# A change to a kernel

A Trainium2 kernel in raw Bass. Each change is traced through the code before it is run; then its result is given, and at the end why.

## The inputs

From the reference program:

~~~python
D_MODEL = 1024
BATCH = 1
SEQ = 1024
DEPTH = 1
RWKV_HEAD = 64
D_RWKV = D_MODEL // 2
N_RWKV_HEADS = D_RWKV // RWKV_HEAD
DECAY_LORA = 64
AAA_LORA = 64
GATE_LORA = 160
LN_X_EPS = 64e-5
D_CONV = D_MODEL // 2
CONV_WIDTH = 3
N_MEM = 256
N_XHEADS = 4
XHEAD_DIM = D_MODEL // N_XHEADS
D_FF = 4 * D_MODEL
RMS_EPS = 1e-6
SPLITS = (D_RWKV, D_RWKV, D_RWKV, DECAY_LORA, AAA_LORA, GATE_LORA,
          D_CONV, D_CONV, D_CONV,
          D_MODEL, D_MODEL)
D_IN = sum(SPLITS)
RWKV_COLS = 3 * D_RWKV + DECAY_LORA + AAA_LORA + GATE_LORA
CHUNK = 64
SB_BLOCK = 128
EPS = 1e-6
DN_HEADS = 4
DN_DK = 128
DN_DV = 128
DN_CONV = 4
SB_HEADS = 8
SB_DH = 64
DN_WIDTH = DN_HEADS * DN_DV
SB_WIDTH = SB_HEADS * SB_DH
N_BRANCH = 2
A_QKV1 = 2 * DN_HEADS * DN_DK + DN_WIDTH
A_Z1 = A_QKV1 + DN_WIDTH
A_B1 = A_Z1 + DN_HEADS
A_A1 = A_B1 + DN_HEADS
B_QKV1 = A_A1 + 3 * SB_WIDTH
B_Z1 = B_QKV1 + SB_WIDTH
G1 = B_Z1 + N_BRANCH * D_MODEL
PROJ_WIDTH = G1
_drawn_inputs = setup_inputs
def setup_inputs(seed=0):
    out = dict(first_inputs(seed))
    for name, value in second_inputs(seed + 1).items():
        if name != "x":
            out[name + "_2"] = value
    return out
def setup_inputs(seed=0):
    import zlib
    import numpy as np
    out = dict(_drawn_inputs(seed))
    spreads = {}
    factors = {'b_gate': 8.0,
     'w_lora_w': 8.0,
     'a0': 5.452,
     'k_k': 3.851,
     'k_a': 3.616,
     'ln_x_w': 3.795,
     'ln_x_b': 8.0,
     'norm_xattn': 8.0,
     'norm_mem': 6.83,
     'norm_gain_2': 4.627,
     'b_gate_2': 8.0,
     'dn_out_gain_2': 8.0,
     'sb_q_gain_2': 8.0,
     'sb_k_gain_2': 8.0}
    for name, (base, spread) in spreads.items():
        noise = np.random.default_rng([zlib.crc32(name.encode()), seed]).standard_normal(out[name].shape)
        drawn = base * np.exp(spread * noise) if base else spread * noise
        out[name] = __import__('jax').numpy.asarray(drawn.astype(out[name].dtype))
    for name, factor in factors.items():
        out[name] = (out[name] * factor).astype(out[name].dtype)
    return out
~~~

## The kernel

This version passes the check below. Parts that the changes do not touch are left out, as marked.

~~~python
from contextlib import ExitStack
import concourse.bass as bass
from concourse import mybir
F32 = mybir.dt.float32
F32R = mybir.dt.float32r
ALU = mybir.AluOpType
ACT = mybir.ActivationFunctionType
AX_X = mybir.AxisListType.X
P = 128
SEQ = 1024
HALF = 512
D = 1024
KT = D // P
# ... lines 14 to 30 left out
def wait(eng, sem, value):
    if not (isinstance(value, int) and value <= 0):
        eng.wait_ge(sem, value)
def apart(c, eng):
    eng.sem_inc(c.passed, 1)
class Steps:
    def __init__(self, sem):
        self.sem, self.total, self.shift = sem, 0, 0
    def mark(self, ins):
        ins.then_inc(self.sem, 1)
        self.total += 1
        return self.total + self.shift
    def wait(self, eng, value=None):
        wait(eng, self.sem, self.total + self.shift if value is None else value)
# ... lines 45 to 56 left out
def first(i):
# ... lines 58 to 60 left out
class Weights:
# ... lines 62 to 65 left out
        self.slots = 3 if self.per % 3 == 0 else 2
# ... lines 67 to 81 left out
        c, s, src = self.core, self.slot(u), self.sources[u](i)
# ... lines 83 to 135 left out
    def multiply_early(self, pe, parts, hi, lo, before, banks=None):
# ... lines 137 to 174 left out
    def subtract(self, eng, beside=None):
# ... lines 176 to 185 left out
    def ready(self, pe, i, u):
        pe.wait_ge(self.core.w_split, self.t0 + i * self.per + (u + 1))
    def done(self, eng, i, u):
        eng.wait_ge(self.core.tile_done, self.t0 + i * self.per + (u + 1))
    def multiply(self, pe, u, out, hi, lo, kts=range(KT), offset=0, width=HALF, before=None, half=0):
# ... lines 191 to 201 left out
class LateNorm:
    def __init__(self, c, name, weights, dst, gain=None):
        self.c, self.name, self.weights, self.dst = c, name, weights, dst
        self.gain = (lambda k: vec(c, gain, k)) if gain else (lambda k: c.both_gains[:, k:k + 1])
# ... lines 206 to 209 left out
        self.rounded, self.split, self.squared, self.added = (self.c.sem(f"{self.name}_{n}")
                                                              for n in ("rounded", "split", "squared", "added"))
        self.totalled, self.summed, self.made = (self.c.sem(f"{self.name}_{n}") for n in ("totalled", "summed", "made"))
    def round(self, act, k):
        c = self.c
        act.activation(self.dst[0][:, k], c.x[:, k], ACT.Copy, scale=self.gain(k)).then_inc(self.rounded, 1)
# ... lines 216 to 222 left out
    def dve_rest(self, dve, k):
        c = self.c
        hi, lo = self.dst
# ... lines 226 to 240 left out
    def act_root(self, act):
        act.wait_ge(self.summed, 1)
        act.activation(self.factor[:], self.c.ps[:, 4:6].rearrange("p b n -> p (b n)"), ACT.Sqrt, bias=self.c.eps[:, 0:1],
                       scale=1.0 / D).then_inc(self.made, 1)
# ... lines 245 to 285 left out
    def sem(name):
        c.stage_sems.append(ctx.enter_context(nc.semaphore(name)))
        return c.stage_sems[-1]
    c.sem = sem
    c.x = sb("x_t", [P, KT, SEQ])
    c.h_base = (nc.sbuf_base + 31) // 32 * 32
    c.h_hi = sb("h_hi", [P, KT, SEQ], F32R)
    c.h_lo = sb("h_lo", [P, KT, SEQ], F32R)
    c.w_raw = sb("w_raw", [P, 3, KT, P])
    c.w_base = (nc.sbuf_base + 31) // 32 * 32
# ... lines 296 to 312 left out
    c.ps = ctx.enter_context(nc.psum_tensor("ps", [P, 8, HALF], F32))
# ... lines 314 to 327 left out
def at(c, off, name, shape, dt=F32):
    return c.nc.alloc_sbuf_tensor_at(name, shape, dt, offset=(c.aux_base + 31) // 32 * 32 + off)
def at_h(c, off, name, shape, dt=F32):
    return c.nc.alloc_sbuf_tensor_at(name, shape, dt, offset=c.h_base + off)
# ... lines 332 to 339 left out
def add_product(c, name, weights, src, late=None):
# ... lines 341 to 393 left out
def tile_of(src, first=0):
    view = src.rearrange("(k p) n -> p k n", p=P)
    return lambda i, step=1, off=0: view[:, :, bass.ds(i * (step * P) + (first + off * P), P)]
class LastProjection:
    def __init__(self, c, w, merged):
        self.c, self.w, self.merged = c, w, merged
        raw = c.w_raw[:].rearrange("p s k n -> p s (k n)")
        self.raw = [raw[:, s] for s in range(2)]
        flat = [buf[:].rearrange("p s k n -> p s (k n)") for buf in (c.w_hi, c.w_lo)]
        self.hi, self.lo = ([part[:, k] for k in range(2)] for part in flat)
# ... lines 404 to 408 left out
        self.rounded, self.split, self.done, self.taken = (c.sem(f"last_{n}") for n in ("rounded", "split", "done", "taken"))
        self.stored, self.x_in = ([c.sem(f"last_{n}{t}") for t in range(TILES)] for n in ("stored", "x_in"))
    def fetch(self, sp, k):
        wait(sp, self.split, k - 1)
        sp.dma_start(self.raw[k % 2], self.w[k * P:(k + 1) * P, :]).then_inc(self.loaded[k % 2], 16)
# ... lines 414 to 416 left out
    def split_row(self, pool, k):
        c = self.c
        pool.wait_ge(self.loaded[k % 2], 16 * (k // 2 + 1))
        pool.tensor_tensor(self.hi[k], self.raw[k % 2], c.ones[:, 0:1].broadcast_to([P, D]), ALU.mult).then_inc(self.rounded, 1)
        pool.wait_ge(self.rounded, k + 1)
        pool.tensor_tensor(self.lo[k], self.raw[k % 2], self.hi[k].bitcast(F32), ALU.subtract).then_inc(self.split, 1)
# ... lines 423 to 430 left out
        cut = slice(half * HALF, (half + 1) * HALF)
# ... lines 432 to 443 left out
    def run(self, out):
        c = self.c
        with c.nc.Block() as block:
# ... lines 447 to 473 left out
            def _(pe):
                for k in range(2, KT):
                    pe.wait_ge(self.split, k + 1)
                    for t in range(TILES):
                        last = self.products(pe, 0, k, t)
                        if k == KT - 1:
                            last.then_inc(self.done, 1)
                for t in range(TILES):
# ... lines 482 to 484 left out
                    last.then_inc(self.done, 1)
            @block.vector
            def _(dve):
                for n in range(2 * TILES):
                    t = n % TILES
                    dve.wait_ge(self.done, n + 1)
                    dve.wait_ge(self.x_in[t], 16 * (n // TILES + 1))
                    dve.tensor_tensor(self.out[t][:], self.out[t][:], c.ps[:, t], ALU.add).then_inc(self.taken, 1)
# ... lines 493 to 503 stand in the diff
        self.down = d["w_down"][0].rearrange("(k p) n -> p k n", p=P)
# ... lines 505 to 552 stand in the diff
            sp.wait_ge(self.pooled, self.released(unit - RAW))
        into, sem = c.w_raw[:, unit % RAW], self.loaded[unit % RAW]
        if unit < KT:
            sp.dma_start(into, self.xo(unit)).then_inc(sem, 16)
            return
        g, m = divmod(unit - KT, 8)
        if m < 4:
            sp.dma_start(into, self.up(4 * g + m)).then_inc(sem, 16)
        else:
            part = self.down[:, HK * g:HK * (g + 1), 2 * P * (m - 4):2 * P * (m - 3)]
            sp.dma_start(into.rearrange("p k n -> p (k n)").rearrange("p (k n) -> p k n", k=HK), part).then_inc(sem, 16)
    def load_first(self, sp):
        for unit in range(RAW):
# ... lines 566 to 624 stand in the diff
                before(k)
            for w, a in ((w_hi, hi), (w_hi, lo), (w_lo, hi)):
                last = pe.matmul(out, w[:, k], a(k), start=start and k == 0 and w is w_hi and a is hi,
# ... lines 628 to 637 stand in the diff
                if before:
                    before(at_k)
                for w, a in ((w_hi, hi), (w_hi, lo), (w_lo, hi)):
                    for h, bank in enumerate(banks):
                        last = pe.matmul(ps[:, bank], w[:, j], a[:, at_k, h * HALF:(h + 1) * HALF],
                                         start=at_k == 0 and w is w_hi and a is hi, stop=at_k == KT - 1 and w is w_lo)
            last.then_inc(self.used, 1)
    def multiply_early(self, pe, parts, hi, lo, before, banks=None):
        self.plain_tile(pe, 0, range(2), hi, lo, before)
class MlpNorm(LateNorm):
    def __init__(self, c, aux):
        self.c, self.name = c, "norm_mlp"
        self.gain = lambda k: vec(c, "norm_mlp", k)
        self.factor = c.nc.alloc_sbuf_tensor_at("norm_mlp_factor", [P, SEQ], F32, offset=c.w_base + 4096 * RING)
# ... lines 652 to 654 left out
        self.squared, self.added, self.totalled = (c.sem(f"norm_mlp_{n}") for n in ("squared", "added", "totalled"))
        self.columned, self.inverted, self.spread, self.kept = (
            c.sem(f"norm_mlp_{n}") for n in ("columned", "inverted", "spread", "kept"))
        self.bank = 7
# ... lines 659 to 665 left out
    def dve_invert(self, dve):
        dve.wait_ge(self.columned, 1)
        dve.tensor_scalar(self.columns[:], self.c.ps[:, self.bank, 0:2 * TILES], 1.0 / D, EPS, ALU.mult, ALU.add).then_inc(self.inverted, 1)
        dve.wait_ge(self.inverted, 1)
        dve.reciprocal(self.columns[:], self.columns[:]).then_inc(self.inverted, 1)
    def pe_spread(self, pe, h):
# ... lines 672 to 674 left out
        for t in range(4):
            one = self.columns[:, 2 * (4 * h + t):2 * (4 * h + t) + 1].broadcast_to([P, P])
            last = pe.matmul(c.ps[:, self.bank, t * P:(t + 1) * P], one, c.ident[:], start=True, stop=True, skip_group_check=True)
        last.then_inc(self.spread, 1)
    def act_keep(self, act, h):
        act.wait_ge(self.spread, h + 1)
        act.copy(self.factor[:, h * HALF:(h + 1) * HALF], self.c.ps[:, self.bank]).then_inc(self.kept, 1)
def xo_mlp(c, s, src, late):
    nc, ps = c.nc, c.ps
    br_hi, br_lo = src
# ... lines 685 to 711 stand in the diff
    late.weights.begin()
    with nc.Block() as block:
        @block.sync
        def _(sp):
            for unit in range(RAW, s.units):
                s.fetch(sp, unit)
            for u in range(2):
                sp.wait_ge(s.pooled, s.released(s.units - RAW + u))
                late.weights.fetch(sp, u, 0)
        @block.gpsimd
        def _(pool):
# ... lines 723 to 732 stand in the diff
            late.weights.ahead = 2
        @block.tensor
        def _(pe):
# ... lines 736 to 778 stand in the diff
                        if k == HK - 1:
                            last.then_inc(s.used if place else half_done, 1)
            def down(g, n):
                o = s.down_op(g, n)
                for place, h in enumerate(down_halves(n)):
                    wait(pe, down_free, 16 * g + 2 * n + place - 2)
# ... lines 785 to 900 stand in the diff
                        act.wait_ge(down_free, 16 * g + 2 * n + 2)
                        late.act(act, n)
        @block.vector
        def _(dve):
# ... lines 905 to 1021 stand in the diff
                            dve.wait_ge(s.used, s.down_op(g, n) + 1)
                        else:
                            dve.wait_ge(half_done, 8 * g + n + 1)
                        dve.tensor_tensor(c.x[:, n, half[h]], c.x[:, n, half[h]], ps[:, bank_of(g, n, place)], ALU.add).then_inc(down_free, 1)
# ... lines 1026 to 1037 left out
DECAY = -0.6065306597126334
STORED = ["a_t", "r_t", "k_t", "b_t", "v_t", "bonus_t", "gate_t"]
class LoraTail:
    def __init__(self, c, weights):
        self.c, self.weights = c, weights
    def act_copy(self, act, plain, mu):
        c = self.c
        self.weights.done(act, 0, 2)
        act.copy(plain[:, 0:1], c.eps[:, 3:4]).then_inc(self.copied, 1)
        act.activation(plain[:, 1:SEQ + 1], c.ps[:, 4:6].rearrange("p b n -> p (b n)"), ACT.Copy, scale=mu).then_inc(self.copied, 1)
    def act_sigmoid(self, act, plain):
        act.wait_ge(self.mixed, 1)
        act.activation(self.c.gate_in2[0:32, :], plain[0:32, 0:SEQ], ACT.Sigmoid).then_inc(self.made, 1)
    def dve(self, dve, plain, rest):
        c = self.c
        dve.wait_ge(self.copied, 2)
        dve.scalar_tensor_tensor(out=plain[:, 0:SEQ], in0=c.ps[:, 4:6].rearrange("p b n -> p (b n)"), scalar=rest,
                                 in1=plain[:, 0:SEQ], op0=ALU.mult, op1=ALU.add).then_inc(self.mixed, 1)
def rwkv_features(c):
# ... lines 1057 to 1063 left out
    def buf(name, width=SEQ):
# ... lines 1065 to 1068 left out
    plain = [buf(f"plain_{n}", SEQ + 1) for n in "krv"]
    k, r, v_b = (p[:, 0:SEQ] for p in plain)
    log_w, a_gate, gate, kk, kf, b_b, rk, l_b, e_neg = (
        buf(n) for n in ("log_w", "a_gate", "gate", "kk", "kf", "b", "rk", "l", "e_neg"))
# ... lines 1073 to 1076 left out
    rest = buf("rest", 16)
# ... lines 1078 to 1090 left out
    src = dict(zip(STORED, (kk[:], r, kf[:], b_b[:], v_b, bonus[:], gate[:])))
# ... lines 1092 to 1094 left out
    def build(scan_in, tail):
        weights.begin()
        with nc.Block() as block:
            @block.sync
            def _(sp):
                def store(i, n, sem, count):
                    sp.wait_ge(sem, count)
# ... lines 1102 to 1187 left out
            def _(act):
# ... lines 1189 to 1202 left out
                def copy(i, n):
                    weights.done(act, i, n)
                    if n:
                        wait(act, stored[("r_t", "v_t")[n - 1]], 16 * i)
                    act.copy(plain[n][:, 0:1], c.eps[:, 3:4]).then_inc(copied, 1)
                    act.activation(plain[n][:, 1:SEQ + 1], both(2 * n), ACT.Copy,
                                   scale=vec(c, "mu_shift", i + order[n])).then_inc(copied, 1)
# ... lines 1210 to 1321 left out
        for n, src in enumerate((c.ident, c.upper, c.upper_eq)):
# ... lines 1323 to 1350 left out
def inverse_pe(pe, n, products, masks, i, dve_events, banks, n_t, t, start="tt0"):
    pe.wait_ge(masks, nth(dve_events, start if n == 1 else f"tt{n - 1}", i))
    for h in range(4):
        cut = slice(h * P, (h + 1) * P)
# ... lines 1355 to 1359 left out
        cut = slice(h * P, (h + 1) * P)
# ... lines 1361 to 1372 left out
    for bank, buf, which in ((banks[1], t, 0), (banks[2], t_t, 1)):
# ... lines 1374 to 1385 left out
def numbered(order):
    count = {}
# ... lines 1388 to 1394 left out
        self.src = [c.scratch[f"rwkv_{n}"].rearrange("a p n -> p a n") for n in STORED[:5]]
# ... lines 1396 to 1415 left out
    def wait(self, eng, i):
        eng.wait_ge(self.loaded[i % 2], 64 * (i // 2 + (1 if i % 2 else 2)))
def rwkv_scan(c, following, first_in):
    nc = c.nc
    ps = c.ps
    base = first_in.size
    def buf(name, shape, at_weights=False):
# ... lines 1423 to 1460 left out
    src = first_in.src
    loads = 12
    def product(eng, name, i):
        if i >= 0:
            eng.wait_ge(products, pe_count[name, i])
# ... lines 1466 to 1468 left out
    def copy(eng, name, i):
        if i >= 0:
            eng.wait_ge(copied, act_count[name, i])
# ... lines 1472 to 1482 left out
    with nc.Block() as block:
# ... lines 1484 to 1528 left out
        def _(pool):
# ... lines 1530 to 1533 left out
            def scale(i, n):
# ... lines 1535 to 1737 left out
        def _(act):
            act.activation(factor[:], c.lend[:].rearrange("p c (n two) -> p two c n", two=2), ACT.Exp,
                           scale=DECAY).then_inc(factored, 1)
# ... lines 1741 to 1864 left out
BRANCH = KT * SEQ * 4
def place(buf, i, h):
    return buf[:, bass.ds(i, 1), h * HALF:(h + 1) * HALF].rearrange("p a n -> p (a n)")
# ... lines 1868 to 1876 left out
        self.src = [c.scratch[f"rwkv_{n}"] for n in ("y", "bonus_t", "gate_t")]
# ... lines 1878 to 1880 left out
        cut = slice(h * HALF, (h + 1) * HALF)
# ... lines 1882 to 1885 left out
        cut = slice(h * HALF, (h + 1) * HALF)
# ... lines 1887 to 1935 left out
        self.src = [c.scratch[f"second_{n}"] for n in ("oa", "z")]
# ... lines 1937 to 1939 left out
        cut = slice(h * HALF, (h + 1) * HALF)
# ... lines 1941 to 1966 left out
        v.mark(dve.scalar_tensor_tensor(out=o, in0=o, scalar=vec(c, "dn_out_gain_2"), in1=self.root[:],
                                        op0=ALU.mult, op1=ALU.mult))
# ... lines 1969 to 1980 left out
        self.copied, self.product, self.ended, self.made, self.rounded, self.split = (
            c.sem(f"conv_{n}") for n in ("copied", "product", "ended", "made", "rounded", "split"))
# ... lines 1983 to 2053 left out
    def build(side, sig, after=None, late=None, following=lambda sp, weights: None):
# ... lines 2055 to 2163 left out
                def evict(i, u):
                    weights.done(dve, i, u)
                    wait(dve, gated, i * per + u)
                    apart(c, dve)
                    dve.tensor_tensor(fresh[:], c.ps[:, 2 * (u % 2):2 * (u % 2) + 2].rearrange("p b n -> p (b n)"), factor[:],
                                      ALU.mult).then_inc(freed, 1)
# ... lines 2170 to 2190 left out
    src = c.scratch[f"{name}_gates"]
# ... lines 2192 to 2197 left out
        scaled, made = ([c.sem(f"{name}_{n}{h}") for h in range(2)] for n in ("scaled", "made"))
# ... lines 2199 to 2325 left out
        for dst, src in self.pieces(group):
# ... lines 2327 to 2337 left out
        self.sums = at(c, 65536 + 4 * PER_BLOCK * P + 4 * N_MASKS * BLOCK, "square_sums", [P, 2 + TILES])
# ... lines 2339 to 2347 left out
        for t, src in enumerate(self.tiles):
# ... lines 2349 to 2357 left out
        def keep(buf, pattern, base, mult, op=ALU.is_ge, fill=0.0):
# ... lines 2359 to 2362 left out
        for buf, value in ((c.ident, 0.0), (c.ones, 1.0), (c.ones_64, 1.0), (c.upper, 1.0),
                           (c.upper_eq, 1.0), (c.lower, 1.0), (c.level_t, 0.0)):
# ... lines 2365 to 2415 left out
    def copy(self, dve, t):
        c = self.c
        dve.wait_ge(self.turned, t + 1)
        dst = c.x[:, :, (t - 2) * P:(t - 1) * P] if t > 1 else self.mem_t[:, :, t * P:(t + 1) * P]
        dve.tensor_copy(dst, c.ps[:, 2 * (t % 2):2 * (t % 2) + 2, :].rearrange("p b (k n) -> p (b k) n", n=P)).then_inc(self.copied, 1)
# ... lines 2421 to 2438 left out
        self.raw = [at(c, 16384 + 4096 * s, f"kv_raw{s}", [P, D]) for s in range(self.RAW)]
        self.hi = [at(c, 32768 + 4096 * s, f"kv_hi{s}", [P, D], F32R) for s in range(3)]
        self.lo = [at(c, 45056 + 4096 * s, f"kv_lo{s}", [P, D], F32R) for s in range(3)]
# ... lines 2442 to 2447 left out
        self.rounded, self.split, self.done = c.sem("kv_rounded"), c.sem("kv_split"), c.sem("kv_done")
# ... lines 2449 to 2452 left out
        half, k = divmod(j, KT)
# ... lines 2454 to 2462 left out
    def round(self, act, j):
        act.wait_ge(self.loaded[j % self.RAW], 16 * (j // self.RAW + 1))
        wait(act, self.done, j - 2)
        act.copy(self.hi[j % 3][:], self.raw[j % self.RAW][:]).then_inc(self.rounded, 1)
# ... lines 2467 to 2471 left out
        c, (half, k) = self.c, divmod(j, KT)
# ... lines 2473 to 2504 left out
        self.scaled, self.rounded, self.split = (c.sem(f"mix_{n}") for n in ("scaled", "rounded", "split"))
# ... lines 2506 to 2511 left out
        c, sums = self.c, self.start.sums
# ... lines 2513 to 2537 left out
    def round(self, act, k):
        act.wait_ge(self.scaled, k + 1)
        act.copy(self.c.h_hi[:, k], self.whole[k % 2][:]).then_inc(self.rounded, 1)
# ... lines 2541 to 2547 left out
    memory = MemoryKeys(c, start)
    norm = MixNorm(c, start)
# ... lines 2550 to 2559 left out
    plain = at(c, 20480, "lora_plain", [P, 2, SEQ + 1])
# ... lines 2561 to 2748 left out
    ps = c.ps
# ... lines 2750 to 2861 left out
SB_HEAD = 64
# ... lines 2863 to 2929 left out
def second_projections(c, late):
# ... lines 2931 to 2937 left out
    raw = at(c, 0, "p2_raw", [P, 2, SEQ + 8])
# ... lines 2939 to 2956 left out
    tapped, gated, normed, plain = (c.sem(f"p2_{n}") for n in ("tapped", "gated", "normed", "plain"))
# ... lines 2958 to 2961 left out
    gain = dict(sq="sb_q_gain_2", sk="sb_k_gain_2")
# ... lines 2963 to 2986 left out
    with nc.Block() as block:
# ... lines 2988 to 3059 left out
        def _(pe):
# ... lines 3061 to 3089 left out
            def sums(n, i):
# ... lines 3091 to 3096 left out
            for i in range(CT):
                amid = {2: ("sq", 1), 3: ("sk", 5), 4: ("q", 2), 6: ("k", 5)} if first(i) else \
                    {1: ("sq", 4), 3: ("sk", 5), 4: ("q", 2), 6: ("k", 5)}
                for u, n in enumerate(kinds):
# ... lines 3101 to 3103 left out
                    m, at_k = amid.get(u, (None, None))
# ... lines 3105 to 3117 left out
        def _(act):
# ... lines 3119 to 3122 left out
            act.activation(late.factor[:], c.ps[:, 6:8].rearrange("p b n -> p (b n)"), ACT.Sqrt, bias=c.eps[:, 5:6],
                           scale=1.0 / D).then_inc(factor_made, 1)
            act.activation(late.root[:], c.ps[:, 4:6].rearrange("p b n -> p (b n)"), ACT.Sqrt, bias=c.eps[:, 0:1],
                           scale=1.0 / D).then_inc(root_made, 1)
# ... lines 3127 to 3152 left out
            def root_of(m, i):
                act.wait_ge(summed, nth(NORM, m, i))
                wait(act, normed, nth(NORM, m, i) - 1)
                act.activation(root[:], c.ps[:, 4:6].rearrange("p b n -> p (b n)"), ACT.Sqrt,
                               bias=c.eps[:, 4:5] if m == "sq" else c.eps[:, 0:1],
                               scale=1.0 / SB_HEAD if m == "sk" else 1.0).then_inc(rooted, 1)
# ... lines 3159 to 3214 left out
        def _(dve):
# ... lines 3216 to 3259 left out
            def taps(n, i):
# ... lines 3261 to 3264 left out
                for tap in (3, 2, 1, 0):
                    scale = vec(c, "conv_w_2", i + (tap * 3 * CT + conv_row[n]))
# ... lines 3267 to 3269 left out
                    else:
                        v.wait(dve)
                        ins = dve.scalar_tensor_tensor(out=dst, in0=src, scalar=scale, in1=dst, op0=ALU.mult, op1=ALU.add)
# ... lines 3273 to 3349 left out
def delta_rule(c, following):
    nc = c.nc
    ps = c.ps
# ... lines 3353 to 3387 left out
    rest, v_new = (buf_w(n, [P, 2, P]) for n in ("rest", "v_new"))
# ... lines 3389 to 3391 left out
    w_base = 20480
# ... lines 3393 to 3405 left out
    def numbered(order):
        count = {}
# ... lines 3408 to 3413 left out
    def product(eng, name, j):
        if j >= 0:
            eng.wait_ge(products, pe_count[name, j])
# ... lines 3417 to 3419 left out
    def copy(eng, name, j):
        if j >= 0:
            eng.wait_ge(copied, act_count[name, j])
# ... lines 3423 to 3918 left out
class StickInputs:
    def __init__(self, c):
        self.c = c
        raw, hi, lo = c.w_base - 12288, c.w_base, c.w_base + 12288
# ... lines 3923 to 3925 left out
        self.src = {n: c.scratch[f"second_s{n}"] for n in "qkv"}
# ... lines 3927 to 3934 left out
def stick_breaking(c, following, inputs):
    nc = c.nc
    offset = 0
# ... lines 3938 to 3968 left out
    ps = c.ps
# ... lines 3970 to 4157 left out
def first_block(c):
# ... lines 4159 to 4167 left out
    c.br_lo = at(c, BRANCH, "branch_lo", [P, KT, SEQ], F32R)
    side = RwkvOutput(c)
    merge_weights, merge_1 = merge(c, "mix", d["w_proj_a"][0], d["w_proj_b"][0])
    sig = [at(c, BRANCH + 4 * (CT + n) * SEQ, f"mix_sig{n}", [P, SEQ])[:] for n in range(2)]
    gate(side, sig, after=ShortConv(c, side, merge_weights))
    out_weights = residual_weights(c, d["w_out_mix"][0])
    merge_1(out_weights)
    h, branches = (c.h_hi, c.h_lo), (c.br_hi, c.br_lo)
    query_weights, query = queries(c)
# ... lines 4177 to 4183 stand in the diff
    return final
def build(nc, dram, out):
    with ExitStack() as ctx:
        c = open_core(nc, ctx, dram)
# ... lines 4188 to 4190 left out
def kernel(**inputs):
# ... lines 4192 to 4196 left out
    dram = {name: nc.dram_tensor(f"in_{name}_dram", list(arrays[f"in_{name}_dram"].shape), F32, kind="ExternalInput").ap()
            for name in _INS}
    out = nc.dram_tensor("out_0_dram", [1, SEQ, D], F32, kind="ExternalOutput").ap()
# ... lines 4200 to 4203 left out
~~~

## The check

Each version is built for the chip and then run in the instruction-level simulator with its race detector on. The run must end, and the outputs must be finite and agree with the reference within bounds. A version can fail by a data race, a semaphore race, a deadlock, NaN or inf, wrong values, a read of memory that it has not written, or a refusal by the build. The simulator fills memory that was never written with NaN and refuses most reads of bytes that still belong to an earlier tile. The race detector takes semaphore waits and drains, with what follows from them, as order. Queue order serves between TensorE's matmuls and transposes, except in the row-tile case below; on another engine it does not order a compute instruction's write after an earlier compute instruction's read, whatever the distance. It also counts as data races, when nothing orders them, two engines on one PSUM bank and 32-partition quadrant, reads included; two matmuls from different row tiles of one tiling mode into one bank and quadrant; and two Pool instructions in which different Q7 cores both read or both write the same 16 partitions, the cores being counted from each operand's start partition. A wait on an engine's compute instruction covers its earlier compute instructions. Most reads of SBUF or PSUM bytes last written under another tensor's name are refused, padding included.

## Change 1, to the kernel above

~~~diff
--- before.py
+++ after.py
@@ -493,11 +493,8 @@
 RAW, RING = 3, 5
 HK = KT // 2
 GROUPS = 8
-class MlpStream:
-    PAIR_OPS, GROUP_OPS = 7, 22
-    SUM1, LO0, SUM3, LO1, LO2, SUM4, SUM5, LO3, LO4, LO5, LO6 = range(1, 12)
-    LO = (LO0, LO1, LO2, LO3, LO4, LO5, LO6)
-    SUMS = {1: SUM1, 3: SUM3, 4: SUM4, 5: SUM5}
+class HalfStream:
+    GROUP_OPS = 16
     def __init__(self, c):
         self.c, d = c, c.dram
         self.xo, self.up = tile_of(d["w_xo"][0]), tile_of(d["w_up"][0])
@@ -505,48 +502,30 @@
         slots = [(c.nc.alloc_sbuf_tensor_at(f"op_hi{s}", [P, HK, P], F32R, offset=c.w_base + 4096 * s),
                   c.nc.alloc_sbuf_tensor_at(f"op_lo{s}", [P, HK, P], F32R, offset=c.w_base + 4096 * s + 2048)) for s in range(RING)]
         self.slots = slots
-        self.sums = [c.nc.alloc_sbuf_tensor_at(f"op_sum{s}", [P, HK, P], F32, offset=c.w_base + 4096 * s + 2048) for s in range(RING)]
         self.loaded = [c.sem(f"op_loaded{s}") for s in range(RAW)]
         self.rounded, self.pooled, self.used = (c.sem(f"op_{n}") for n in ("rounded", "pooled", "used"))
         self.units, self.total = KT + 8 * GROUPS, 2 * KT + self.GROUP_OPS * GROUPS
-    def pair_op(self, g, q):
-        return 2 * KT + self.GROUP_OPS * g + self.PAIR_OPS * q
+    def up_op(self, g, n):
+        return 2 * KT + self.GROUP_OPS * g + 2 * n
     def down_op(self, g, n):
-        return self.pair_op(g, 2) + n
-    def pair_pool(self, g, q):
-        return 2 * KT + 30 * g + 11 * q
-    def down_pool(self, g, n):
-        return self.pair_pool(g, 2) + n
+        return 2 * KT + self.GROUP_OPS * g + KT + n
     def hi(self, o):
         return self.slots[(o + 1) % RING][0]
     def lo(self, o):
         return self.slots[(o + 1) % RING][1]
-    def sum(self, o):
-        return self.sums[(o + 1) % RING][:]
     def place(self, o):
         if o < 2 * KT:
-            return "plain", o // 2, o % 2, o + 1
+            return o // 2, self.raw(o // 2, o % 2)
         g, m = divmod(o - 2 * KT, self.GROUP_OPS)
-        if m >= 2 * self.PAIR_OPS:
-            n = m - 2 * self.PAIR_OPS
-            return "down", KT + 8 * g + 4 + n // 2, n % 2, self.down_pool(g, n) + 1
-        q, m = divmod(m, self.PAIR_OPS)
-        return "pair", KT + 8 * g + 2 * q, m, self.pair_pool(g, q)
-    def ready(self, o):
-        kind, unit, m, count = self.place(o)
-        return count + self.LO[m] if kind == "pair" else count
+        unit = KT + 8 * g + m // 2
+        return unit, self.raw(unit, m % 2) if m < KT else self.raw_down(unit, m % 2)
     def raw(self, unit, half):
         return self.c.w_raw[:, unit % RAW, half * HK:(half + 1) * HK]
     def raw_down(self, unit, half):
         whole = self.c.w_raw[:, unit % RAW].rearrange("p k n -> p (k n)").rearrange("p (k n) -> p k n", k=HK)
         return whole[:, :, half * P:(half + 1) * P]
     def released(self, unit):
-        if unit < KT:
-            return 2 * unit + 2
-        g, m = divmod(unit - KT, 8)
-        if m >= 4:
-            return self.down_pool(g, 2 * (m - 4) + 1) + 1
-        return self.pair_pool(g, m // 2) + (self.LO6 if m % 2 else self.SUM5)
+        return 2 * unit + 2
     def fetch(self, sp, unit):
         c = self.c
         if unit >= RAW:
@@ -566,59 +545,27 @@
             self.fetch(sp, unit)
     def wait_loaded(self, eng, unit):
         eng.wait_ge(self.loaded[unit % RAW], 16 * (unit // RAW + 1))
-    def source(self, o):
-        kind, unit, m, count = self.place(o)
-        if kind == "plain":
-            return unit, self.raw(unit, m)
-        if kind == "down":
-            return unit, self.raw_down(unit, m)
-        if m in self.SUMS:
-            return None, self.sum(o)
-        return unit + (m == 6), self.raw(unit + (m == 6), 0 if m == 0 else 1)
     def round(self, act, o):
         if o >= self.total:
             return
-        kind, unit, m, count = self.place(o)
+        unit, src = self.place(o)
         wait(act, self.used, o - RING + 1)
-        at_unit, src = self.source(o)
-        if at_unit is None:
-            act.wait_ge(self.pooled, count + self.SUMS[m])
-        else:
-            self.wait_loaded(act, at_unit)
+        self.wait_loaded(act, unit)
         act.copy(self.hi(o)[:], src).then_inc(self.rounded, 1)
     def round_pool(self, pool, o):
-        at_unit, src = self.source(o)
-        self.wait_loaded(pool, at_unit)
+        unit, src = self.place(o)
+        self.wait_loaded(pool, unit)
         pool.tensor_tensor(self.hi(o)[:], src, self.c.ones[:].unsqueeze(1).broadcast_to([P, HK, P]), ALU.mult).then_inc(self.rounded, 1)
     def rest(self, pool, o):
-        at_unit, src = self.source(o)
+        unit, src = self.place(o)
         pool.wait_ge(self.rounded, o + 1)
         pool.tensor_tensor(self.lo(o)[:], src, self.hi(o)[:].bitcast(F32), ALU.subtract).then_inc(self.pooled, 1)
-    def sum_into(self, pool, o, a, b, op, after):
-        wait(pool, self.used, o - RING + 1)
-        wait(pool, self.pooled, after)
-        pool.tensor_tensor(self.sum(o), a, b, op).then_inc(self.pooled, 1)
     def split_first(self, pool):
         for o in range(RING):
             self.round_pool(pool, o)
             self.rest(pool, o)
-    def pool_pair(self, pool, g, q):
-        o, unit, count = self.pair_op(g, q), KT + 8 * g + 2 * q, self.pair_pool(g, q)
-        a11, a12, a21, a22 = self.raw(unit, 0), self.raw(unit, 1), self.raw(unit + 1, 0), self.raw(unit + 1, 1)
-        s1, s2 = self.sum(o + 1), self.sum(o + 3)
-        self.wait_loaded(pool, unit + 1)
-        self.sum_into(pool, o + 1, a21, a22, ALU.add, 0)
-        self.wait_loaded(pool, unit)
-        self.rest(pool, o)
-        self.sum_into(pool, o + 3, s1, a11, ALU.subtract, count + self.SUM1)
-        self.rest(pool, o + 1)
-        self.rest(pool, o + 2)
-        self.sum_into(pool, o + 4, a21, a11, ALU.subtract, 0)
-        self.sum_into(pool, o + 5, a12, s2, ALU.subtract, count + self.SUM3)
-        for m in (3, 4, 5, 6):
-            self.rest(pool, o + m)
     def product(self, pe, o, out, hi, lo, start=True, stop=True, before=None):
-        pe.wait_ge(self.pooled, self.ready(o))
+        pe.wait_ge(self.pooled, o + 1)
         w_hi, w_lo = self.hi(o), self.lo(o)
         for k in range(HK):
             if before:
@@ -628,10 +575,12 @@
                                  stop=stop and k == HK - 1 and w is w_lo, skip_group_check=True)
         return last
     def plain_tile(self, pe, k, banks, hi, lo, before=None):
+        self.tile(pe, 2 * k, banks, hi, lo, before)
+    def tile(self, pe, at_op, banks, hi, lo, before=None):
         ps = self.c.ps
         for half in range(2):
-            o = 2 * k + half
-            pe.wait_ge(self.pooled, self.ready(o))
+            o = at_op + half
+            pe.wait_ge(self.pooled, o + 1)
             w_hi, w_lo = self.hi(o), self.lo(o)
             for j in range(HK):
                 at_k = HK * half + j
@@ -685,27 +634,15 @@
     half = [slice(0, HALF), slice(HALF, SEQ)]
     hid_hi, hid_lo = (at(c, BRANCH + 16384 * n, f"hid_{name}", [P, HK, SEQ], F32R) for n, name in enumerate(("hi", "lo")))
     rectified = at(c, BRANCH + 16384, "hid_rectified", [P, HK, SEQ])
-    t3, t4 = ([at(c, 16384 * n + 8192 * m, f"mlp_t{n + 3}{'hl'[m]}", [P, HK, HALF], F32R) for m in range(2)] for n in range(2))
-    t2 = [at(c, 2 * BRANCH + 8192 * m, f"mlp_t2{'hl'[m]}", [P, HK, HALF], F32R) for m in range(2)]
     norm = MlpNorm(c, 2 * BRANCH + 16384)
-    kept_fifth = at(c, 2 * BRANCH + 16384, "mlp_fifth", [P, HALF])
     assert c.aux_base + 32 + 2 * BRANCH + 16384 + 4096 + 8 * TILES <= 229376
     gain = norm.gain
-    A, B, C, DD, E = range(5)
-    added, diffed, zed, formed = (c.sem(f"xo_{n}") for n in ("added", "diffed", "zed", "formed"))
-    h_rounded, h_split, t_rounded, t_split = (c.sem(f"mlp_{n}") for n in ("h_rounded", "h_split", "t_rounded", "t_split"))
-    xcopied, xadded = c.sem("mlp_xcopied"), c.sem("mlp_xadded")
+    added = c.sem("xo_added")
+    h_rounded, h_split = (c.sem(f"mlp_{n}") for n in ("h_rounded", "h_split"))
     evicted, hid_rounded, hid_ready = c.sem("hid_evicted"), c.sem("hid_rounded"), c.sem("hid_ready")
     half_done, down_free = c.sem("down_half_done"), c.sem("down_free")
-    def fifth(p):
-        return kept_fifth[:] if p else rectified[:, HK - 1, half[1]]
-    b11 = [lambda k, buf=buf: buf[:, k, half[0]] for buf in (c.h_hi, c.h_lo)]
-    t1 = [lambda k, buf=buf: buf[:, k, half[1]] for buf in (c.h_hi, c.h_lo)]
-    b21 = [lambda k, buf=buf: buf[:, HK + k, half[0]] for buf in (c.h_hi, c.h_lo)]
-    b22 = [lambda k, buf=buf: buf[:, HK + k, half[1]] for buf in (c.h_hi, c.h_lo)]
-    t2_at, t3_at, t4_at = ([lambda k, buf=buf: buf[:, k] for buf in t] for t in (t2, t3, t4))
     def down_halves(n):
-        return (1, 0) if n == 0 else (0, 1)
+        return 0, 1
     def bank_of(g, n, place):
         return 5 + (16 * g + 2 * n + place) % 3
     late.begin()
@@ -723,10 +660,8 @@
             for o in range(RING, 2 * KT):
                 s.rest(pool, o)
             for g in range(GROUPS):
-                for q in range(2):
-                    s.pool_pair(pool, g, q)
-                for n in range(KT):
-                    s.rest(pool, s.down_op(g, n))
+                for o in range(s.up_op(g, 0), s.up_op(g + 1, 0)):
+                    s.rest(pool, o)
             for u in range(2):
                 pool.wait_ge(s.used, s.total - 2 + u)
                 late.weights.split_tile(pool, 0, u)
@@ -736,43 +671,30 @@
             for k in range(1, KT):
                 wait(pe, added, k - 1)
                 s.plain_tile(pe, k, (2 * (k % 2), 2 * (k % 2) + 1), br_hi, br_lo)
-            def pair(g, q):
-                p, o = 2 * g + q, s.pair_op(g, q)
-                def after_split(sem, first):
-                    return (lambda k: pe.wait_ge(sem, first + k + 1)) if p == 0 else None
-                if p:
-                    pe.wait_ge(hid_ready, 4 * p - 3)
-                else:
+            def up(g, n):
+                m = HK * g + n
+                for u in range(2):
+                    wait(pe, hid_ready, 2 * m + u - 3)
+                if m == 0:
                     pe.wait_ge(added, KT - 1)
-                s.product(pe, o, ps[:, A], *b11, before=after_split(h_split, 0)).then_inc(s.used, 1)
-                wait(pe, hid_ready, 4 * p - 2)
-                s.product(pe, o + 1, ps[:, E], *t1, before=after_split(t_split, 0)).then_inc(s.used, 1)
-                pe.wait_ge(xcopied, 3 * p + 1)
-                s.product(pe, o + 2, ps[:, A], *b21, start=False, before=after_split(h_split, HK)).then_inc(s.used, 1)
-                s.product(pe, o + 3, ps[:, B], *t2_at, start=False, before=after_split(t_split, HK)).then_inc(s.used, 1)
-                if p == 0:
+                s.tile(pe, s.up_op(g, n), (2 * (n % 2), 2 * (n % 2) + 1), c.h_hi, c.h_lo,
+                       (lambda k: pe.wait_ge(h_split, k + 1)) if m == 0 else None)
+                if m == 0:
                     norm.pe_columns(pe)
-                pe.wait_ge(xadded, 2 * p + 1)
-                s.product(pe, o + 4, ps[:, B], *t3_at, start=False, before=after_split(t_split, 2 * HK)).then_inc(s.used, 1)
-                if p == 0:
+                if m == 1:
                     norm.pe_spread(pe, 0)
-                s.product(pe, o + 5, ps[:, C], *b22, start=False).then_inc(s.used, 1)
-                if p == 0:
                     norm.pe_spread(pe, 1)
-                pe.wait_ge(xcopied, 3 * p + 3)
-                s.product(pe, o + 6, ps[:, DD], *t4_at, start=False, before=after_split(t_split, 3 * HK)).then_inc(s.used, 1)
             def down_first(g):
                 o, done = s.down_op(g, 0), 8 * g
-                pe.wait_ge(s.pooled, s.ready(o))
+                pe.wait_ge(s.pooled, o + 1)
                 for place in range(2):
                     wait(pe, down_free, 16 * g + place - 2)
                 if g == 0:
-                    pe.wait_ge(t_split, 4 * HK)
                     pe.wait_ge(norm.kept, 2)
                 w_hi, w_lo = s.hi(o), s.lo(o)
                 for k in range(HK):
                     for place, h in enumerate(down_halves(0)):
-                        pe.wait_ge(hid_ready, done + (4, 4, 7 - h, 6 + 2 * (1 - h))[k] if k != 2 else done + (5, 7)[h])
+                        pe.wait_ge(hid_ready, done + 2 * k + h + 1)
                         for w, a in ((w_hi, hid_hi), (w_hi, hid_lo), (w_lo, hid_hi)):
                             last = pe.matmul(ps[:, bank_of(g, 0, place)], w[:, k], a[:, k, half[h]],
                                              start=k == 0 and w is w_hi and a is hid_hi, stop=k == HK - 1 and w is w_lo)
@@ -785,116 +707,38 @@
                     last = s.product(pe, o, ps[:, bank_of(g, n, place)], lambda k: hid_hi[:, k, half[h]], lambda k: hid_lo[:, k, half[h]])
                     last.then_inc(s.used if place else half_done, 1)
             for g in range(GROUPS):
-                for q in range(2):
-                    pair(g, q)
+                for n in range(HK):
+                    up(g, n)
                 down_first(g)
                 for n in range(1, KT):
                     down(g, n)
             late.weights.multiply_early(pe, [([ps[:, 0], ps[:, 1]], range(KT))], *late.dst, lambda k: pe.wait_ge(late.split, k + 1))
         @block.scalar
         def _(act):
-            def form_bank(k):
-                return 6 + k % 2
-            def scaled(k, bank):
-                act.activation(ps[:, bank], c.x[:, k, half[1]], ACT.Copy, scale=gain(k)).then_inc(zed, 1)
-            def round_t2(k):
-                act.wait_ge(formed, k + 1)
-                act.copy(t2[0][:, k], ps[:, form_bank(k)]).then_inc(t_rounded, 1)
             s.round(act, RING)
             for k in range(KT):
                 if k:
                     s.round(act, 2 * k + 4)
                     s.round(act, 2 * k + 5)
                 act.wait_ge(added, k + 1)
-                if k < HK:
-                    act.activation(c.h_hi[:, k, half[0]], c.x[:, k, half[0]], ACT.Copy, scale=gain(k)).then_inc(h_rounded, 1)
-                    act.wait_ge(diffed, k + 1)
-                    act.activation(c.h_hi[:, k, half[1]], ps[:, 4 + k % 2], ACT.Copy, scale=gain(k)).then_inc(t_rounded, 1)
-                else:
-                    wait(act, t_split, k - 1 if k >= HK + 2 else 0)
-                    scaled(k, form_bank(k))
-                    act.activation(c.h_hi[:, k], c.x[:, k], ACT.Copy, scale=gain(k)).then_inc(h_rounded, 1)
-                    if k > HK:
-                        round_t2(k - HK - 1)
+                act.activation(c.h_hi[:, k], c.x[:, k], ACT.Copy, scale=gain(k)).then_inc(h_rounded, 1)
                 norm.square(act, k)
-            round_t2(HK - 1)
-            def seed_u(p):
-                act.wait_ge(s.used, s.pair_op(p // 2, p % 2) + 1)
-                wait(act, xadded, 2 * p)
-                act.copy(ps[:, B], ps[:, A]).then_inc(xcopied, 1)
-            def keep_fifth(p):
-                act.wait_ge(s.used, s.pair_op(p // 2, p % 2) + 2)
-                wait(act, xadded, 2 * p)
-                act.copy(fifth(p), ps[:, E]).then_inc(xcopied, 1)
-            def seed_last(p):
-                act.wait_ge(s.used, s.pair_op(p // 2, p % 2) + 5)
-                wait(act, hid_ready, 4 * p)
-                act.copy(ps[:, DD], ps[:, B]).then_inc(xcopied, 1)
-            def round_hidden(p, n, k, h, bank):
-                act.wait_ge(evicted, 4 * p + n + 1)
-                act.copy(hid_hi[:, 2 * (p % 2) + k, half[h]], ps[:, bank]).then_inc(hid_rounded, 1)
-            def begin_third(k):
-                wait(act, t_split, 2 * HK + k - 1 if k > 1 else k * (HK + 3))
-                scaled(HK + k, 5 + k % 2)
-            def begin_fourth(k):
-                act.wait_ge(t_split, 2 * HK + k + 3 if k < 2 else 3 * HK + k - 1)
-                scaled(HK + k, 5 + k % 2)
-            def round_third(k):
-                act.wait_ge(formed, HK + k + 1)
-                act.copy(t3[0][:, k], ps[:, 5 + k % 2]).then_inc(t_rounded, 1)
-            def round_fourth(k):
-                act.wait_ge(formed, 2 * HK + k + 1)
-                act.copy(t4[0][:, k], ps[:, 5 + k % 2]).then_inc(t_rounded, 1)
-            o = s.pair_op(0, 0)
-            seed_u(0)
-            s.round(act, o + 4)
-            keep_fifth(0)
-            s.round(act, o + 5)
-            begin_third(0)
-            begin_third(1)
-            for k in range(HK):
-                round_third(k)
-                if k + 2 < HK:
-                    begin_third(k + 2)
-            s.round(act, o + 6)
-            begin_fourth(0)
-            begin_fourth(1)
-            round_fourth(0)
-            begin_fourth(2)
-            seed_last(0)
-            norm.act_keep(act, 0)
-            round_fourth(1)
-            begin_fourth(3)
-            s.round(act, o + 7)
-            round_fourth(2)
-            round_fourth(3)
-            norm.act_keep(act, 1)
-            s.round(act, o + 8)
-            round_hidden(0, 0, 0, 0, A)
-            s.round(act, o + 9)
-            round_hidden(0, 1, 1, 1, E)
-            round_hidden(0, 2, 0, 1, C)
-            s.round(act, o + 10)
-            round_hidden(0, 3, 1, 0, DD)
+            def round_hidden(m, h):
+                act.wait_ge(evicted, 2 * m + h + 1)
+                act.copy(hid_hi[:, m % HK, half[h]], ps[:, 2 * (m % 2) + h]).then_inc(hid_rounded, 1)
             for g in range(GROUPS):
-                for q in range(2):
-                    p, o = 2 * g + q, s.pair_op(g, q)
-                    if p == 0:
-                        continue
-                    seed_u(p)
+                for n in range(HK):
+                    m, o = HK * g + n, s.up_op(g, n)
                     s.round(act, o + 4)
-                    keep_fifth(p)
+                    if m == 1:
+                        norm.act_keep(act, 0)
+                        norm.act_keep(act, 1)
+                        for h in range(2):
+                            round_hidden(0, h)
                     s.round(act, o + 5)
-                    s.round(act, o + 6)
-                    round_hidden(p, 0, 0, 0, A)
-                    s.round(act, o + 7)
-                    seed_last(p)
-                    s.round(act, o + 8)
-                    round_hidden(p, 1, 1, 1, E)
-                    s.round(act, o + 9)
-                    round_hidden(p, 2, 0, 1, C)
-                    s.round(act, o + 10)
-                    round_hidden(p, 3, 1, 0, DD)
+                    if m:
+                        for h in range(2):
+                            round_hidden(m, h)
                 for n in range(KT):
                     s.round(act, s.down_op(g, n) + 4)
                     if g == GROUPS - 1:
@@ -905,117 +749,43 @@
             v = c.v_steps
             def split_b(k):
                 dve.wait_ge(h_rounded, k + 1)
-                cut = half[0] if k < HK else slice(0, SEQ)
-                dve.scalar_tensor_tensor(out=c.h_lo[:, k, cut], in0=c.x[:, k, cut], scalar=gain(k), in1=c.h_hi[:, k, cut].bitcast(F32),
+                dve.scalar_tensor_tensor(out=c.h_lo[:, k], in0=c.x[:, k], scalar=gain(k), in1=c.h_hi[:, k].bitcast(F32),
                                          op0=ALU.mult, op1=ALU.subtract).then_inc(h_split, 1)
-            def split_t1(k):
-                dve.wait_ge(t_rounded, k + 1)
-                dve.scalar_tensor_tensor(out=c.h_lo[:, k, half[1]], in0=ps[:, 4 + k % 2], scalar=gain(k),
-                                         in1=c.h_hi[:, k, half[1]].bitcast(F32), op0=ALU.mult, op1=ALU.subtract).then_inc(t_split, 1)
-            def less(k, h, bank):
-                v.mark(dve.scalar_tensor_tensor(out=ps[:, bank], in0=c.x[:, k, half[h]], scalar=gain(k), in1=ps[:, bank],
-                                                op0=ALU.mult, op1=ALU.subtract))
-                v.wait(dve)
-            def form_t2(k):
-                dve.wait_ge(zed, k + 1)
-                less(k, 1, 6 + k % 2)
-                less(k, 0, 6 + k % 2)
-                dve.sem_inc(formed, 1)
-            def form_t3(k):
-                dve.wait_ge(zed, HK + k + 1)
-                less(k, 1, 5 + k % 2)
-                dve.sem_inc(formed, 1)
-            def form_t4(k):
-                dve.wait_ge(zed, 2 * HK + k + 1)
-                less(k, 1, 5 + k % 2)
-                less(k, 0, 5 + k % 2)
-                less(HK + k, 0, 5 + k % 2)
-                dve.sem_inc(formed, 1)
-            def split_t(t, n, k, bank):
-                dve.wait_ge(t_rounded, HK * n + k + 1)
-                dve.tensor_tensor(t[1][:, k], ps[:, bank], t[0][:, k].bitcast(F32), ALU.subtract).then_inc(t_split, 1)
             for k in range(KT):
                 dve.wait_ge(s.used, 2 * k + 2)
                 dve.tensor_tensor(c.x[:, k], c.x[:, k], ps[:, 2 * (k % 2):2 * (k % 2) + 2, :].rearrange("p b n -> p (b n)"),
                                   ALU.add).then_inc(added, 1)
-                if k < HK:
-                    dve.wait_ge(added, k + 1)
-                    dve.tensor_tensor(ps[:, 4 + k % 2], c.x[:, k, half[1]], c.x[:, k, half[0]], ALU.subtract).then_inc(diffed, 1)
                 if k:
                     split_b(k - 1)
-                    if k <= HK:
-                        split_t1(k - 1)
-                    else:
-                        form_t2(k - 1 - HK)
-                        if k > HK + 1:
-                            split_t(t2, 1, k - 2 - HK, 6 + k % 2)
                 if k > 1:
                     norm.dve_add(dve, k - 1)
-            form_t2(HK - 1)
             split_b(KT - 1)
-            split_t(t2, 1, HK - 2, 6)
-            split_t(t2, 1, HK - 1, 7)
             norm.dve_total(dve)
-            def add_fifth(p):
-                o = s.pair_op(p // 2, p % 2)
-                dve.wait_ge(s.used, o + 4)
-                dve.wait_ge(xcopied, 3 * p + 2)
-                dve.tensor_tensor(ps[:, C], ps[:, B], fifth(p), ALU.add).then_inc(xadded, 1)
-            def end_fifth(p):
-                o = s.pair_op(p // 2, p % 2)
-                dve.wait_ge(s.used, o + 5)
-                dve.wait_ge(xcopied, 3 * p + 3)
-                dve.tensor_tensor(ps[:, E], ps[:, B], fifth(p), ALU.add).then_inc(xadded, 1)
-            def evict(p, product, k, h, bank):
-                dve.wait_ge(s.used, s.pair_op(p // 2, p % 2) + product + 1)
-                r = rectified[:, 2 * (p % 2) + k, half[h]]
+            def evict(m, h):
+                if h == 0:
+                    dve.wait_ge(s.used, s.up_op(m // HK, m % HK) + 2)
+                bank, r = 2 * (m % 2) + h, rectified[:, m % HK, half[h]]
                 v.mark(dve.scalar_tensor_tensor(out=r, in0=ps[:, bank], scalar=0.0, in1=norm.factor[:, half[h]], op0=ALU.max,
                                                 op1=ALU.mult))
                 v.wait(dve)
                 dve.scalar_tensor_tensor(out=ps[:, bank], in0=ps[:, bank], scalar=0.0, in1=r, op0=ALU.max,
                                          op1=ALU.mult).then_inc(evicted, 1)
-            def split_hidden(p, n, k, h, bank):
-                at_k = 2 * (p % 2) + k
-                dve.wait_ge(hid_rounded, 4 * p + n + 1)
-                dve.tensor_tensor(hid_lo[:, at_k, half[h]], ps[:, bank], hid_hi[:, at_k, half[h]].bitcast(F32),
+            def split_hidden(m, h):
+                dve.wait_ge(hid_rounded, 2 * m + h + 1)
+                dve.tensor_tensor(hid_lo[:, m % HK, half[h]], ps[:, 2 * (m % 2) + h], hid_hi[:, m % HK, half[h]].bitcast(F32),
                                   ALU.subtract).then_inc(hid_ready, 1)
-            form_t3(0)
-            form_t3(1)
-            split_t(t3, 2, 0, 5)
-            form_t3(2)
-            split_t(t3, 2, 1, 6)
-            add_fifth(0)
-            form_t3(3)
-            split_t(t3, 2, 2, 5)
             norm.dve_invert(dve)
-            split_t(t3, 2, 3, 6)
-            form_t4(0)
-            form_t4(1)
-            split_t(t4, 3, 0, 5)
-            form_t4(2)
-            split_t(t4, 3, 1, 6)
-            form_t4(3)
-            split_t(t4, 3, 2, 5)
-            split_t(t4, 3, 3, 6)
             dve.tensor_tensor(c.both_gains[:], c.vec[:, c.col["norm_final"]:c.col["norm_final"] + KT],
                               c.vec[:, c.col["norm_gain_2"]:c.col["norm_gain_2"] + KT], ALU.mult).then_inc(late.gains, 1)
             for g in range(GROUPS):
-                for q in range(2):
-                    p = 2 * g + q
-                    if p == 0:
+                for n in range(HK):
+                    m = HK * g + n
+                    if m == 0:
                         dve.wait_ge(norm.kept, 2)
-                    evict(p, 2, 0, 0, A)
-                    if p:
-                        add_fifth(p)
-                    split_hidden(p, 0, 0, 0, A)
-                    end_fifth(p)
-                    dve.wait_ge(xadded, 2 * p + 2)
-                    evict(p, 4, 1, 1, E)
-                    evict(p, 5, 0, 1, C)
-                    split_hidden(p, 1, 1, 1, E)
-                    evict(p, 6, 1, 0, DD)
-                    split_hidden(p, 2, 0, 1, C)
-                    split_hidden(p, 3, 1, 0, DD)
+                    for h in range(2):
+                        evict(m, h)
+                    for h in range(2):
+                        split_hidden(m, h)
                 for n in range(KT):
                     for place, h in enumerate(down_halves(n)):
                         if place:
@@ -4177,7 +3947,7 @@
     late = LateNorm(c, "norm_xattn", query_weights, branches, "norm_xattn")
     add_product(c, "out_mix", out_weights, h, late)
     query(late)
-    stream = MlpStream(c)
+    stream = HalfStream(c)
     attention(c, stream)
     final = LateNorms(c, second_weights(c), h)
     xo_mlp(c, stream, branches, final)
~~~

### Trace

1. The hunks, in order.
 - `MlpStream` becomes `HalfStream`: 16 ops a group instead of 22. `place`, `released` and `down_op` are renumbered, `up_op` replaces `pair_op`, and the `op_sum` tensors go. Slots stay `slots[(o + 1) % RING]`, semaphores `op_loaded`, `rounded`, `pooled`, `used`.
 - `source`, `sum_into` and `pool_pair` go; `rest` and `product` use `o + 1` counts, and `round` waits for `used` at `o - RING + 1`.
 - `plain_tile` now calls a general `tile(at_op, banks, ...)`.
 - In `xo_mlp`, t2, t3, t4, `kept_fifth` and their semaphores go, and `down_halves` is always `0, 1`.
 - Pool runs `rest` over 16 ops a group; PE runs `up(g, n)` in banks 0–3 instead of `pair`.
 - ACT and DVE lose the t and seed work; evictions are indexed by `m` and `h`.
 - `first_block` builds `HalfStream`.

2. Counting. `total` is 16 + 16·8 = 144 and `units` is 8 + 64 = 72, so there are two ops per unit. Op 24 gives g=0, m=8, unit 12, `raw_down(12, 0)`. Unit 12 is fetched with m=4, the first 256 down columns. Op 143 gives unit 71, half 1. `released(unit) = 2 * unit + 2` is exactly the pooled count after that unit's second op. `rest` waits for `rounded`, so ACT's read of the raw slot is covered too. This closes.

3. Does ACT issue every round once, in order? Before the loop comes 5; k=1..7 gives 6..19. `up_op(0, n) + 4, + 5` gives 20..27; `down_op(0, n) + 4` gives 28..35; group 1 starts at 36. In the last group, down gives 140..147, and those from 144 return through `o >= self.total`. The order holds.

4. Deadlock at the start? PE runs ops 16 and 17, rounded at k=6 and k=7 with 18 and 19. ACT's round 20 needs used 16 and round 21 needs used 17. At m=1, round 22 needs used 18, then ACT waits for spread. PE reaches the spreads after ops 18 and 19, which need nothing further from ACT. `pe_columns` sits after tile 0, and DVE's `dve_total` precedes `dve_invert`. The hidden start of `pe_spread` is left out, but the printed keep order is 0 then 1. DVE then evicts m=0 after kept 2, ACT rounds it, and hid_ready reaches 2. PE tile 2 waits for 1 and 2; ops 20 and 21 are already rounded. ACT m=2 needs used 20 and 21 for ops 24 and 25; op 20 runs once hid_ready is 2. Tile 3 needs hid_ready 4 and ops 22, 23, rounded during m=1. Closed.

5. PSUM. Tile m uses banks 2(m%2) and the next; its wait reaches 2m−2, the split count of tile m−2. At m=0, `added` 7 frees xo tile 6 in banks 0 and 1. Before tile 1, `h_split` 8 follows `added` 8, freeing banks 2 and 3. Down transfers rotate through 5, 6, 7; index i waits for `down_free` i−2, so the eviction of i−3 is done. Bank 7 is protected by `norm.kept` 2. ACT on bank h reads after `evicted`, and DVE splits after `hid_rounded`. No two engines meet there.

6. Is `rectified` safe over `hid_lo`? Both begin at BRANCH + 16384. `evict` writes `r`, waits through `v.wait(dve)`, reads it under the same name, and `split_hidden` then overwrites it as `hid_lo`. At m=4 the eviction waits for used 34, behind every down op of group 0 (24..31). `hid_hi` follows through `evicted`. The overlay with `br_lo` is first written after used 18, past the xo products. Safe.

7. Operands. The second `evict` instruction has one PSUM input and an SBUF input. The Trainium skill's PSUM page allows at most one PSUM tensor input to VectorE and requires 4-byte writes; both hold. `h_hi` and `h_lo` are now written over the whole row before PE waits `h_split` k+1. The final `late.act` overwrites `h_hi` only after a group 7 down eviction, behind the up matmuls. Closed.

8. The handover at the end. SP waits for `released(69)` = 140 and `released(70)` = 142, matching units 69 and 70 in raw slots 0 and 1. Pool then runs `pool.wait_ge(s.used, s.total - 2 + u)` and `late.weights.split_tile(pool, 0, u)`. With total 144, u=0 needs used 142, meaning ops through 141 are finished; ops 142 and 143 may still be read by PE.

9. Which bytes do those ops hold? `slots[(o + 1) % RING]` puts op 142 in 143 % 5 = 3 and op 143 in 144 % 5 = 4. Slot 3 is `w_base` + 12288..16384, slot 4 is + 16384..20480. The late weights live over the same region: `StickInputs` has `hi, lo = c.w_base, c.w_base + 12288`, agreeing with three 4096-byte slots each. Weight tile 0 therefore covers + 0..4096 for hi and + 12288..16384 for lo, if `slot(0)` is 0.

10. The body of `slot` and `split_tile` is left out; can the old numbers settle it? Before, total was 16 + 22·8 = 192. At used 190, ops 190 and 191 were live in slots 191 % 5 = 1 and 192 % 5 = 2. A weight tile 0 in slot 1 or 2 would have written its hi over one of them, so the passing code fits slot 0, whose lo is op slot 3, free then. Tile 1 at used 191 left only op slot 2 live, while its bytes are op slots 1 and 4. The old end count was thus aligned to the ring.

11. With 144 the alignment is lost. Tile 0's lo write lands on slot 3 while op 142 streams from it: two halves, 24 matmuls after used 142. Tile 1, at used 143, writes lo into slot 4 while op 143 is read. No other printed wait of Pool follows PE's last ops: `s.pooled` and `late.weights` loading only precede them. Pool's own `rest` for 142 and 143 orders the earlier writes, not PE's reads.

12. Ranking: the earlier counts, banks and overlays close. The first fault is the unordered Pool write against the PE read of op slot 3, then slot 4. It may also give PE bytes under another name or wrong last columns, but the missing order exists on every schedule, so the forecast is a data race in SBUF.

Verdict before the run: it fails with a data race (chance of passing: 10 in 100).

### Result

The version read memory that it had not written, or went out of bounds.

~~~text
RuntimeError: Attempt to read data for sbuf tensor op_hi3_9531 (id: 139) accessed memory that's potentially conflicting with
  - w_lo (line 283, 
~~~

## Trying a fix

Steps 8 to 11 found this: the read named is `op_hi3_9531`, op 142's slot, and the conflicting writer is `w_lo`, likely late tile 0; the message is cut there. Tile 0 must wait for used 143 and tile 1 for 144; shifting the ring instead would also move the slots filled during attention.

~~~diff
--- before.py
+++ after.py
@@ -664,5 +664,5 @@
                     s.rest(pool, o)
             for u in range(2):
-                pool.wait_ge(s.used, s.total - 2 + u)
+                pool.wait_ge(s.used, s.total - 1 + u)
                 late.weights.split_tile(pool, 0, u)
             late.weights.ahead = 2
~~~

Used 143 means op 142 has left slot 3, and used 144 means op 143 has left slot 4, so both late tiles then write free bytes. PE issues ops 142 and 143 before `multiply_early`, so the later waits cannot close a cycle, and 144 is exactly the final count. The raw fetches keep counts that fit 72 units. What remains is a fault in left-out code, or a race that the stopped run hid. Chance of passing: 87 in 100.

The patched version passed the check.

The run confirms that the two later counts order both weight tiles after the op reads on their bytes; the patched version was not run on a chip. The patch cures the fault: ops 142 and 143 occupy slots 3 and 4, which the low parts reuse. Each wait stands before the whole split, so it also holds back any write of the high part into slot 0 or 1, which no unfinished op holds by then. It gives up the overlap of tile 0's split with op 142 and of tile 1's with op 143. That the late tiles use slots 0 and 1 rests on left-out lines.

## Why change 1 failed

The deciding rule is the check's refusal of bytes last written under another name; the missing order comes from the code. Before the change, a total of 192 put the last two ops in slots 1 and 2, clear of each weight tile when its wait passed.

A chip could go wrong too: the Trainium skill's overview calls unsynchronised access by independent engines a real hazard, and op 142 could multiply late weights.

The trace in hindsight. Steps 8 to 11 reached the cause with correct numbers. Step 12 went wrong. It said the missing order "may also give PE bytes under another name" and ranked a data race ahead of it, without checking which refusal comes first. The check states that "Most reads of SBUF or PSUM bytes last written under another tensor's name are refused, padding included." Op 142 has 24 matmuls after Pool's wait can pass; in this run a weight read came after the `w_lo` write, and that read stopped the run. The forecast should have weighed a refused read as well.

The second collision, tile 1's low part on slot 4 under op 143, is real in the failing arithmetic. It was not the one reported; the patched version closes it too, by making tile 1 wait for used 144.

To carry over. When a change alters the number of ops through a ring whose memory a later stage reuses under other tensor names, recompute the last ops' slots against that stage's release count. If the old owner still has reads left after an unordered overwrite, weigh the name refusal as well as the race report.
